# A change to a kernel

A Trainium2 kernel in Tile. Each change is traced through the code before it is run; then its result is given, and at the end why.

## The inputs

From the reference program:

~~~python
D_MODEL = 1024
BATCH = 1
SEQ = 1024
DEPTH = 1
N_Q_HEADS = 8
N_KV_HEADS = 2
HEAD_DIM = 64
WINDOW = 128
ATTN_BLOCK = WINDOW
ROPE_THETA = 10000.0
MLSTM_HEADS = 4
MLSTM_HEAD_DIM = 128
MLSTM_CHUNK = 64
CONV_WIDTH = 4
D_FF = -(-8 * D_MODEL // (3 * 256)) * 256
NORM_EPS = 1e-6
ATTN_Q_WIDTH = N_Q_HEADS * HEAD_DIM
ATTN_KV_WIDTH = N_KV_HEADS * HEAD_DIM
MLSTM_WIDTH = MLSTM_HEADS * MLSTM_HEAD_DIM
IN_SPLIT_SIZES = (ATTN_Q_WIDTH, ATTN_KV_WIDTH, ATTN_KV_WIDTH,
                  MLSTM_WIDTH, MLSTM_WIDTH, MLSTM_WIDTH, MLSTM_WIDTH,
                  MLSTM_HEADS, MLSTM_HEADS, D_MODEL, D_MODEL)
IN_WIDTH = sum(IN_SPLIT_SIZES)
RET_HEADS = 8
DSA_HEADS = 8
RET_WIDTH = RET_HEADS * HEAD_DIM
DSA_WIDTH = DSA_HEADS * HEAD_DIM
MIX_WIDTH = RET_WIDTH + DSA_WIDTH
IDX_HEADS = 8
IDX_DIM = 64
TOPK_MAX = 256
RET_CHUNK = 128
Q_BLOCK = 128
D_FF_2 = 2816
CONV_WIDTH_2 = 3
EPS = 1e-6
_drawn_inputs = setup_inputs
def setup_inputs(seed=0):
    out = dict(first_inputs(seed))
    for name, value in second_inputs(seed + 1).items():
        if name != "x":
            out[name + "_2"] = value
    return out
def setup_inputs(seed=0):
    import zlib
    import numpy as np
    out = dict(_drawn_inputs(seed))
    spreads = {}
    factors = {'conv_b': 8.0,
     'attn_sinks': 7.722,
     'mix_norm_post_2': 4.027,
     'ffn_norm_pre_2': 3.753,
     'ffn_norm_post_2': 5.511,
     'conv_b_2': 7.57}
    for name, (base, spread) in spreads.items():
        noise = np.random.default_rng([zlib.crc32(name.encode()), seed]).standard_normal(out[name].shape)
        drawn = base * np.exp(spread * noise) if base else spread * noise
        out[name] = __import__('jax').numpy.asarray(drawn.astype(out[name].dtype))
    for name, factor in factors.items():
        out[name] = (out[name] * factor).astype(out[name].dtype)
    return out
~~~

## The kernel

This version passes the check below. Parts that the changes do not touch are left out, as marked.

~~~python
import itertools
import math
from contextlib import ExitStack
import numpy as np
import concourse.bass as bass
from concourse import mybir
F32 = mybir.dt.float32
F32R = mybir.dt.float32r
BF16 = mybir.dt.bfloat16
I32 = mybir.dt.int32
AF = mybir.ActivationFunctionType
ALU = mybir.AluOpType
AX = mybir.AxisListType
P = 128
S = 1024
D = 1024
NT = S // P
KT = D // P
NF = 22
EPS = 1e-6
HALF = 512
# ... lines 22 to 29 left out
KAPPA = 0.25 / math.sqrt(128.0)
# ... lines 31 to 37 left out
_rest = 2 * math.pi
for _i in range(5):
    _p = math.floor(_rest * 2.0 ** (5 + 8 * _i)) / 2.0 ** (5 + 8 * _i) if _i < 4 else float(np.float32(_rest))
    TWO_PI.append(_p)
# ... lines 42 to 47 left out
class Steps:
    def __init__(self):
        self.now, self.due, self.quota = 0, {}, 0.0
    def at(self, lag, fn, early=False):
        self.due.setdefault((self.now + lag, early), []).append(fn)
    def run(self, early=False):
        for fn in self.due.pop((self.now, early), []):
            fn()
class Builder:
    def __init__(self, tc, I, out, dbg=None):
        self.tc, self.nc, self.I, self.out, self.dbg = tc, tc.nc, I, out, dbg or {}
    def pool(self, es, name, bufs=1, space=None):
        kw = dict(name=name, bufs=bufs, reuse_waits="tile")
        if space is not None:
            kw["space"] = space
        return es.enter_context(self.tc.tile_pool(**kw))
    def setup(self, es):
        nc = self.nc
        self.big = self.pool(es, "big", 3)
        self.wp = self.pool(es, "wp")
        self.cp = self.pool(es, "cp")
        self.rows = self.pool(es, "rows", 3)
        self.psp = es.enter_context(self.tc.tile_pool(name="psp", bufs=8, space=bass.MemoryType.PSUM))
        self.dram = es.enter_context(self.tc.tile_pool(name="dram", bufs=1, space=bass.MemoryType.DRAM))
        self.ident = self.cp.tile([P, P], F32, name="ident")
# ... lines 73 to 79 stand in the diff
        nc.sync.dma_start(self.ccol, self.I["c"])
        self.mhalf = self.cp.tile([P, 8], F32, name="mhalf")
        nc.vector.memset(self.mhalf, -0.5)
        self.zeros = self.cp.tile([P, 8], F32, name="zeros")
        nc.vector.memset(self.zeros, 0.0)
    def ps(self):
        return self.psp.tile([P, 512], F32, tag="pa", bufs=3, name="pa")
    def pd(self):
        return self.psp.tile([P, 512], F32, tag="pd", bufs=4, name="pd")
    def bigtile(self, shape, dt):
        return self.big.tile(shape, dt, tag="big", name="big")
    def mm3(self, ps, lh, ll, rh, rl, start, stop):
        mm = self.nc.tensor.matmul
        mm(ps, lh, rh, start=start, stop=False)
        mm(ps, lh, rl, start=False, stop=False)
        mm(ps, ll, rh, start=False, stop=stop)
    def row(self, src):
        t = self.rows.tile([P, D], F32, tag="row", name="row")
        self.nc.sync.dma_start(t, src.partition_broadcast(P))
        return t
    def rstd(self, pool, ssum, n, width, eps=EPS):
        nc = self.nc
        v = pool.tile([P, width], F32, tag="rs_v", bufs=8, name="rs_v")
        nc.vector.tensor_scalar(v, ssum, 1.0 / n, eps, op0=ALU.mult, op1=ALU.add)
# ... lines 104 to 127 stand in the diff
        W = {("o", i): w for i, w in enumerate(w0)}
        src = lambda kind, i: self.I["wu"][UNITS[names.get(kind, kind)] + i]
        grow, arow, shift = rows
# ... lines 131 to 136 stand in the diff
                slot()
                steps.run()
                steps.now += 1
        def load(tb, x):
            xin = pool.tile([P, D], F32, tag="xin", bufs=2, name="xin")
            nc.sync.dma_start(xin, x[tb * P : (tb + 1) * P, :])
            return xin
        def square(x, ss):
            junk = pool.tile([P, D], BF16, tag="junk", bufs=1, name="junk")
# ... lines 146 to 167 stand in the diff
            c = slice(u * 256, (u + 1) * 256)
            nc.vector.tensor_mul(mix[:, tb, c], ps[:, :256], grow[:, c])
# ... lines 170 to 184 stand in the diff
        for tb, ps in held.items():
            part(0, tb, ps)
        first = [tb for tb in (5, 6, 7, 0, 1, 2, 3, 4) if tb not in held] if held else list(range(NT))
# ... lines 188 to 194 stand in the diff
        hidden, acc = {}, []
        rows2 = rows2()
        def gate_up(f):
            w = W["gu", f]
            prev, pss, cs = [None, None], {}, {}
            def convolve(h, j, ps):
                col = j * NF + f
                wc = [self.cols[:, C_CONV2W + i * 2 * NF + col : C_CONV2W + i * 2 * NF + col + 1] for i in range(3)]
                bc = self.cols[:, C_CONV2B + col : C_CONV2B + col + 1]
                raw = pool.tile([P, 2 + HALF], F32, tag=f"raw{j}", bufs=2, name="craw")
                if h == 0:
                    nc.gpsimd.memset(raw[:, 0:2], 0.0)
                else:
                    nc.gpsimd.tensor_copy(raw[:, 0:2], prev[j][:, HALF : HALF + 2])
                prev[j] = raw
                nc.scalar.activation(raw[:, 2:], ps, AF.Copy)
                cv = cs[j] = pool.tile([P, HALF], F32, tag=f"cv{j}", bufs=2, name="cv")
                nc.scalar.activation(cv, ps, AF.Identity, scale=wc[2], bias=bc)
                nc.vector.scalar_tensor_tensor(cv, raw[:, 1 : 1 + HALF], wc[1], cv, op0=ALU.mult, op1=ALU.add)
                nc.vector.scalar_tensor_tensor(cv, raw[:, 0:HALF], wc[0], cv, op0=ALU.mult, op1=ALU.add)
            def product(h):
                if f not in hidden:
                    hidden[f] = hid_tile([P, 2, S])
                hi, lo = (hidden[f][:, i, h * HALF : (h + 1) * HALF] for i in range(2))
                g, u = (cs[0], cs[1]) if conv else (pss[0], pss[1])
                sg = pool.tile([P, HALF], F32, tag="sg", bufs=2, name="sg")
                nc.scalar.activation(sg, g, AF.Silu)
                nc.vector.tensor_mul(sg, sg, u)
                nc.scalar.activation(hi, sg, AF.Copy)
                nc.gpsimd.tensor_tensor(out=lo, in0=sg, in1=hi.bitcast(F32), op=ALU.subtract)
            def slot(h, j, half):
                if half == 0:
                    pss[j] = self.pd()
                for k in range(4 * half, 4 * half + 4):
                    c = slice(k * 256 + j * P, k * 256 + (j + 1) * P)
                    self.mm3(pss[j], w[0][:, c], w[1][:, c], mid[h][:, 0, k, :], mid[h][:, 1, k, :], k == 0, k == KT - 1)
                if half:
                    if conv:
                        convolve(h, j, pss[j])
                    if j:
                        product(h)
            return [lambda h=h, j=j, half=half: slot(h, j, half) for h in range(2) for j in range(2) for half in range(2)]
        def down(gs, tb, c):
            if not acc:
                acc.append(self.bigtile([P, NT, D], F32))
            ps = self.pd()
            fs = [2 * g + i for g in gs for i in range(2)]
            tok = slice(tb * P, (tb + 1) * P)
            for n, f in enumerate(fs):
                w = W["dn", f // 2]
                cw = slice(f % 2 * D + c * 512, f % 2 * D + (c + 1) * 512)
                self.mm3(ps, hidden[f][:, 0, tok], hidden[f][:, 1, tok], w[0][:, cw], w[1][:, cw], n == 0, n == len(fs) - 1)
            a = acc[0][:, tb, c * 512 : (c + 1) * 512]
            if gs[0] == 0:
                nc.vector.tensor_copy(a, ps)
            else:
                nc.vector.tensor_add(a, a, ps)
# ... lines 252 to 270 stand in the diff
        for g in range(G - 1 if ahead is None else G - 2):
            n = min(NF, 2 * g + 3)
# ... lines 273 to 279 stand in the diff
            for tb in range(NT):
# ... lines 281 to 287 stand in the diff
                ss = column("ss2", 2)
                halves = [slice(c * 512, (c + 1) * 512) for c in range(2)]
                ys = []
                for c, h in enumerate(halves):
                    down((g,), tb, c)
                    square(a[:, h], ss[:, c : c + 1])
                    y = pool.tile([P, HALF], F32, tag="sg", bufs=2, name="sg")
                    nc.gpsimd.tensor_tensor(out=y, in0=a[:, h], in1=rows2[0][:, h], op=ALU.mult)
                    ys.append(y)
                st = column("ss")
                nc.vector.tensor_add(st, ss[:, 0:1], ss[:, 1:2])
                r = self.rstd(pool, st, D, 1)
                for y, h in zip(ys, halves):
                    nc.vector.scalar_tensor_tensor(x[:, h], y, r, x[:, h], op0=ALU.mult, op1=ALU.add)
                    nc.sync.dma_start(x_dst[tb * P :, h], x[:, h])
            run([lambda tb=tb: slot(tb) for tb in range(NT - 1)] + [end])
# ... lines 304 to 324 stand in the diff
        lead = [lambda tb=tb: fn(tb, self.tok_major(nxt, tb, *W[unit], 256)) for tb in range(NT)]
        for i, tb in enumerate(range(n, NT)):
            slots += [lambda tb=tb: second(tb), lead[i]]
        slots += lead[NT - n :]
        k = NT - n + 2 * n
        at = {0: lambda: fetch("dn", G - 1, (1, 2, 2, 3)), 4: lambda: fetch(*unit, (k - 4, k - 4, k - 3, k - 3)),
              k + 3: lambda: fetch(*then, range(4, 8))}
        run([(lambda i=i, s=s: (at.get(i, int)(), s())) for i, s in enumerate(slots)])
        assert not steps.due
        return nxt, W[then]
    def column_sums(self, acc):
        pss = [self.pd() for _ in range(2)]
        for k in range(KT):
            self.nc.tensor.matmul(pss[k // 4][:, k % 4 * P : (k % 4 + 1) * P], acc[:, k * P : (k + 1) * P], self.ones, start=True, stop=True)
        return pss
    def ada_rest(self, j):
        nc = self.nc
        tile = lambda: self.rows.tile([P, D], F32, tag="row", name="row")
        g = (R_GPOSTM, None, R_GPREF, R_GPOSTF)[j]
        c0 = D * (2 + j)
        acc = tile()
        nc.gpsimd.memset(acc, 0.0)
        nc.sync.dma_start(acc[0:1, :], self.I["b_ada"][:, c0 : c0 + D])
        raws = []
        for k in range(KT + 1):
            if k < KT:
                raws.append(tile())
                nc.sync.dma_start(raws[k], self.I["w_ada"][k * P : (k + 1) * P, c0 : c0 + D])
# ... lines 353 to 369 stand in the diff
        nc, I = self.nc, self.I
        xt = self.bigtile([P, KT, S], F32)
        stg = [self.bigtile([P, 4, 2048], F32) for _ in range(2)]
        acc = pool.tile([P, 2048], F32, name="ada_acc")
        ss = pool.tile([P, NT], F32, name="n1_ss")
        eps = pool.tile([P, 1], F32, name="n1_eps")
        nc.gpsimd.memset(eps, EPS)
        nc.gpsimd.memset(acc, 0.0)
        xs = []
        ada = lambda k: nc.sync.dma_start(stg[k // 4][:, k % 4, :], I["w_ada"][k * P : (k + 1) * P, 0:2048])
        for tb in range(NT):
            xin = pool.tile([P, D], F32, tag="xin", bufs=6, name="xin")
            nc.sync.dma_start(xin, I["x"][tb * P : (tb + 1) * P, :])
            xs.append(xin)
            if tb == 5:
                self.load_rope(gp)
                nc.sync.dma_start(acc[0:1, :], I["b_ada"][:, 0:2048])
            if tb >= 5:
                ada(tb - 5)
        for k in range(3, KT):
            ada(k)
        def stat(tb):
            junk = pool.tile([P, D], BF16, tag="junk", bufs=1, name="junk")
            m = ss[:, tb : tb + 1]
            nc.scalar.activation(junk, xs[tb], AF.Square, scale=D ** -0.5, accum_out=m)
            nc.gpsimd.tensor_tensor(out=m, in0=m, in1=eps, op=ALU.add)
            nc.gpsimd.tensor_tensor(out=m, in0=m, in1=self.mhalf[:, 0:1], op=ALU.pow)
        def scale(tb):
            nc.scalar.activation(xs[tb], xs[tb], AF.Copy, scale=ss[:, tb : tb + 1])
        def turn(tb):
            for g in range(2):
                ps = self.ps()
                for k in range(4):
                    kt = g * 4 + k
                    nc.tensor.transpose(ps[:, k * P : (k + 1) * P], xs[tb][:, kt * P : (kt + 1) * P], self.ident)
                nc.scalar.activation(xt[:, g * 4 : g * 4 + 4, tb * P : (tb + 1) * P], ps.rearrange("p (k t) -> p k t", k=4), AF.Copy)
        pipeline(NT, [stat, scale, turn])
        rope_rest = self.rope_tables(pool)
        halves = [slice(0, D), slice(D, 2 * D)]
        for k in range(KT):
            for c in halves if k == KT - 1 else (slice(0, 2 * D),):
                nc.vector.scalar_tensor_tensor(acc[:, c], stg[k // 4][:, k % 4, c], self.ccol[:, k : k + 1], acc[:, c], op0=ALU.mult, op1=ALU.add)
        ab = gp.tile([P, 2, KT], F32, name="n1_ab")
        for i in range(2):
            pss = self.column_sums(acc[:, halves[i]])
            for q, ps in enumerate(pss):
                c = slice(q * 4, q * 4 + 4)
                src = ps.rearrange("p (k t) -> p k t", k=4)[:, :, 0]
                if i == 0:
                    nc.vector.tensor_copy(ab[:, 1, c], src)
                else:
                    nc.vector.scalar_tensor_tensor(ab[:, 0, c], src, 1.0, self.cols[:, C_GPREM + q * 4 : C_GPREM + q * 4 + 4], op0=ALU.add, op1=ALU.mult)
        rope_rest()
        return xt, ab
    def modulate(self, xt, ab, big, h, k):
        nc = self.nc
        src = xt[:, k, h * HALF : (h + 1) * HALF]
        a, b = ab[:, 0, k : k + 1], ab[:, 1, k : k + 1]
        nc.vector.tensor_scalar(src, src, a, b, op0=ALU.mult, op1=ALU.add)
        hi = big[:, 0, k, :]
        nc.scalar.activation(hi, src, AF.Copy)
        return lambda: nc.vector.tensor_tensor(out=big[:, 1, k, :], in0=src, in1=hi.bitcast(F32), op=ALU.subtract)
    def tok_major(self, bigs, tb, wh, wl, n):
        big, tok = bigs[tb // 4], slice(tb % 4 * P, (tb % 4 + 1) * P)
        ps = self.pd()
        for k in range(KT):
            w = slice(k * n, (k + 1) * n)
            self.mm3(ps[:, :n], big[:, 0, k, tok], big[:, 1, k, tok], wh[:, w], wl[:, w], k == 0, k == KT - 1)
        return ps
    def weights_later(self, steps, src, lags, n=2048, lo_engine=None, dst=None):
        nc = self.nc
        raw = self.wp.tile([P, n], F32, tag="raw", bufs=1, name="raw")
        nc.sync.dma_start(raw, src)
        w = []
        m = n // len(lags)
        def piece(i):
            if i == 0:
                for tag in ("whi", "wlo"):
                    w.append(dst([P, n]) if dst else self.wp.tile([P, n], F32R, tag=tag, bufs=2, name=tag))
            c = slice(i * m, (i + 1) * m)
            nc.scalar.activation(w[0][:, c], raw[:, c], AF.Copy)
            (lo_engine or nc.gpsimd).tensor_tensor(out=w[1][:, c], in0=raw[:, c], in1=w[0][:, c].bitcast(F32), op=ALU.subtract)
        for i, lag in enumerate(lags):
            steps.at(lag, lambda i=i: piece(i), early=True)
# ... lines 454 to 481 left out
        for h, dst in enumerate(dsts):
            nc.scalar.activation(
                dst[:, :, tb * P : (tb + 1) * P], ps[:, h * 256 : (h + 1) * 256].rearrange("p (v t) -> p v t", t=P), AF.Copy)
    def split_heads(self, src):
        nc = self.nc
        st = self.t2k("qs", F32R)
# ... lines 488 to 492 left out
    def stack_heads(self, st, dst, dve=False):
        nc = self.nc
        ps = self.ps()
# ... lines 496 to 506 left out
    def rope_tables(self, tmp):
# ... lines 508 to 515 left out
        for scale in (4096.0, 1.0):
# ... lines 517 to 520 left out
        cs = self.rows.tile([P, 2, NT, 64], F32, tag="row", name="cs1")
# ... lines 522 to 536 left out
    def swa_keys(self, steps, kt, va, gates):
        nc = self.nc
        def project(tb, ps):
# ... lines 540 to 542 left out
            st = self.t2k("ks", F32R)
# ... lines 544 to 546 left out
    def swa_unit(self, steps, g, kt, va):
        nc = self.nc
        sink, nsink = self.sinks[:, g * 4 : (g + 1) * 4], self.nsinks[:, g * 4 : (g + 1) * 4]
        def project(tb, ps):
# ... lines 551 to 556 left out
            def turn():
                it["qt"] = self.t2k("qt", F32R)
                self.stack_heads(it["q"], it["qt"])
# ... lines 560 to 582 left out
            def scale():
                den = it["den"]
                nc.vector.reciprocal(den, den)
                for a in range(2):
                    s = it["s"][a][:, : 2 * n].rearrange("p (j t) -> p j t", j=2)
                    nc.gpsimd.tensor_tensor(out=s, in0=s, in1=den[:, 2 * a : 2 * a + 2, None].to_broadcast([P, 2, n]), op=ALU.mult)
# ... lines 589 to 607 left out
            def finish():
                yt = self.t1k("yt")
                nc.scalar.activation(yt, it["y"][:, :256], AF.Copy)
                nc.sync.dma_start(self.ya[:, 2 * g : 2 * g + 2, tb * P : (tb + 1) * P], yt.rearrange("p (j t) -> p j t", j=2))
# ... lines 612 to 619 left out
    def mlstm_gates(self, gates, pool):
# ... lines 621 to 624 left out
        for kind, dst in enumerate((ig, f)):
# ... lines 626 to 632 left out
        nc.scalar.activation(e, e, AF.Exp, scale=-1.0)
# ... lines 634 to 639 left out
        nc.scalar.activation(e, e, AF.Ln, bias=1.0)
# ... lines 641 to 675 left out
        for c in range(2):
# ... lines 677 to 679 left out
            src = ps.rearrange("p (t k r) -> p t k r", t=4, k=4)
# ... lines 681 to 683 left out
        ps = self.ps()
# ... lines 685 to 688 left out
    def mlstm_units(self, pool, p):
        nc = self.nc
        big = self.bigtile([P, 8 * S], F32)
# ... lines 692 to 694 left out
        def conv(w, j, h, ps):
# ... lines 696 to 711 left out
        st = {"qk": qk, "tho": tho}
        def values(tb, ps):
            if tb == 0:
                st["v1"] = pool().tile([P, NT, 2, 130], F32, tag="v1", bufs=1, name="v1")
# ... lines 716 to 720 left out
    def mlstm_pair(self, steps, pool, p, st):
# ... lines 722 to 724 left out
        sts, kws, nums, ys = {}, {}, {}, {}
# ... lines 726 to 794 left out
        def finish(h, c):
            num, (mv, fac) = nums[h], ys[h]
            if c == 0:
                ys[h, "p"] = [self.ps(), self.ps()]
            pys = ys[h, "p"]
            y = self.t1k("lny")
            for j in range(2):
                nc.vector.tensor_scalar(y[:, j * P : (j + 1) * P], num[:, c, j, 0:128], mv[:, c, j, 0:1], fac[:, c, j : j + 1],
                                        op0=ALU.subtract, op1=ALU.mult)
            nc.vector.scalar_tensor_tensor(y, tho[:, h * 4 + c, :], 1.0, y, op0=ALU.add, op1=ALU.mult)
            def turn():
                for j in range(2):
                    nc.tensor.transpose(pys[j][:, c * P : (c + 1) * P], y[:, j * P : (j + 1) * P], self.ident)
                if c == 3:
                    for j in range(2):
                        yt = self.t2k("lnt")
                        hd = 2 * p + j
                        nc.vector.tensor_scalar(yt, pys[j], self.cols[:, C_NORMW + hd : C_NORMW + hd + 1], 0.5, op0=ALU.mult, op1=ALU.mult)
                        nc.sync.dma_start(self.ym[:, hd, h * HALF : (h + 1) * HALF], yt)
            steps.at(1, turn)
# ... lines 815 to 825 left out
        self.nc.scalar.activation(tg, ps, AF.Tanh, scale=0.5)
# ... lines 827 to 829 left out
        raw = self.rows.tile([P, S], F32, tag="row", name="yraw")
# ... lines 831 to 833 left out
    def merge_unit(self, steps, out, u):
        nc = self.nc
        ts = {}
        def fetch(j, h):
            f, tok = 2 * u + j, slice(h * HALF, (h + 1) * HALF)
            ts[j, h] = []
            for b in range(2):
                tg = self.mx.tile([P, HALF], F32, tag=f"mtg{b}", bufs=3 - b, name="mtg")
                nc.sync.dma_start(tg, (self.tga, self.tgm)[b][:, f, tok])
                ts[j, h].append(tg)
# ... lines 844 to 862 left out
    def block1_mixer(self):
# ... lines 864 to 870 left out
        steps = Steps()
        seq = [("qa", 0), ("qa", 1)]
# ... lines 873 to 886 left out
        with ExitStack() as es:
# ... lines 888 to 923 left out
                    pss = [self.pd() if h == 0 else self.psp.tile([P, 512], F32, tag="py", bufs=1, name="py") if q == 3 else self.ps() for q in range(4)]
# ... lines 925 to 935 left out
            for i, (name, u) in enumerate(seq):
# ... lines 937 to 964 left out
                else:
                    if name[:4] == "pair":
                        fn, pace = (lambda j, h, ps: conv(u, j, h, ps)), 0.38
                    else:
# ... lines 969 to 979 left out
                        fn, pace = (lambda j, h, ps: self.branch_gate((self.tga, self.tgm)[p], u, j, h, ps)), 0.38
# ... lines 981 to 1004 left out
    def load_block1_consts(self, pool):
        nc, I = self.nc, self.I
# ... lines 1007 to 1026 left out
    def load_block2_consts(self, pool):
        nc, I = self.nc, self.I
# ... lines 1029 to 1037 left out
    def index_unit(self, steps, kit):
        nc = self.nc
        def project(tb, ps):
# ... lines 1041 to 1044 left out
            st = self.t2k("ks", F32R)
# ... lines 1046 to 1048 left out
    def index_scores(self, steps, u, kit, qring, isc):
        nc = self.nc
        def project(tb, ps):
# ... lines 1052 to 1055 left out
            def scores(h):
                hd = 4 * u + h
                rl = self.rows.tile([P, S], F32, tag="row", name="rl")
# ... lines 1059 to 1063 left out
                sg = self.wsgn[:, tb, hd : hd + 1]
# ... lines 1065 to 1076 left out
    def top_k(self, isc):
# ... lines 1078 to 1087 left out
        for i, tb in enumerate(tbs):
# ... lines 1089 to 1126 left out
        lo, hi, up = (tile(k, I32) for k in ("lo", "hi", "up"))
        lo, hi, ua = lo[:, a0:], hi[:, a0:], up[:, a0:]
        nc.vector.tensor_scalar(lo, ta, 0xFFFF, None, op0=ALU.bitwise_and)
        nc.vector.tensor_scalar(lo, lo, 1.0, None, op0=ALU.add)
        nc.vector.tensor_scalar(hi, ta, 16, 0xFFFF, op0=ALU.logical_shift_right, op1=ALU.bitwise_and)
        nc.vector.tensor_scalar(ua, lo, 16, None, op0=ALU.logical_shift_right)
        nc.vector.tensor_tensor(out=hi, in0=hi, in1=ua, op=ALU.add)
        nc.vector.tensor_scalar(lo, lo, 0xFFFF, None, op0=ALU.bitwise_and)
        nc.vector.scalar_tensor_tensor(ua, hi, 16, lo, op0=ALU.logical_shift_left, op1=ALU.bitwise_or)
# ... lines 1136 to 1148 left out
        for i, tb in reversed(list(enumerate(tbs))):
# ... lines 1150 to 1152 left out
            eq = self.rows.tile([P, S], F32, tag="row", name="tk_eq")
            cum = self.rows.tile([P, S], F32, tag="row", name="tk_cum")
# ... lines 1155 to 1166 left out
    def retention_units(self, steps, g):
        nc = self.nc
        big = self.bigtile([P, 8 * S], F32)
# ... lines 1170 to 1176 left out
        def turn(v, dst, tb):
            ps = self.ps()
            for j in range(2):
                nc.tensor.transpose(ps[:, j * P : (j + 1) * P], v[:, j * P : (j + 1) * P], self.ident)
            nc.scalar.activation(dst[:, :, tb * P : (tb + 1) * P], ps[:, :256].rearrange("p (j t) -> p j t", j=2), AF.Copy)
# ... lines 1182 to 1192 left out
        def gates(tb, ps):
# ... lines 1194 to 1207 left out
            st = self.t2k("rst")
            steps.at(1, scores)
            steps.at(3, lambda: outputs(tb, gt, st.rearrange("p (j e c) -> p j e c", j=2, e=2)))
        def outputs(tb, gt, st):
# ... lines 1212 to 1214 left out
            for j in range(2):
                if tb:
                    nc.tensor.matmul(po[:, j * P : (j + 1) * P], qT[:, j, tok], R[:, j * P : (j + 1) * P], start=True, stop=False, skip_group_check=True)
                for e in range(2):
                    c0 = j * P + e * 64
                    nc.tensor.matmul(po[:, c0 : c0 + 64], st[:, j, e, :], rv[:, tb, c0 : c0 + 64], start=tb == 0, stop=True, skip_group_check=True)
            if tb < NT - 1:
# ... lines 1222 to 1226 left out
                gv = gtab.rearrange("p j d -> p (j d)")
# ... lines 1228 to 1237 left out
            ss = self.mx.tile([P, 4], F32, tag="rss", bufs=2, name="rss")
# ... lines 1239 to 1247 left out
        def finish(tb, o):
            ps = self.ps()
            for j in range(2):
                nc.tensor.transpose(ps[:, j * P : (j + 1) * P], o[:, j * P : (j + 1) * P], self.ident)
            yt = self.t1k("ryt")
            nc.scalar.activation(yt, ps[:, :256], AF.Copy)
            nc.sync.dma_start(self.ret[:, 2 * g : 2 * g + 2, tb * P : (tb + 1) * P], yt.rearrange("p (j t) -> p j t", j=2))
# ... lines 1255 to 1260 left out
    def sparse_load(self, steps, k, qts, lags, dve=False):
        res = {}
        def load(tb, qt, lags):
            q, st = [], {}
            def fetch():
                q.append(self.rows.tile([P, 512], F32, tag="row", name="daq"))
                self.nc.sync.dma_start(q[0], self.aq[tb * P : (tb + 1) * P, :])
            def split(c):
                st[c] = self.split_heads(q[0][:, c * 256 : (c + 1) * 256])
            steps.at(lags[0], fetch)
            for c in range(2):
                steps.at(lags[1 + 2 * c], lambda c=c: split(c))
                steps.at(lags[2 + 2 * c], lambda c=c: self.stack_heads(st[c], qt[:, c * 512 : (c + 1) * 512], dve))
        for i, tb in enumerate((NT - 1 - k, k)):
# ... lines 1275 to 1277 left out
    def sparse_pair(self, steps, k, qts, sring, pring, isc, out):
# ... lines 1279 to 1304 left out
        def scale(s, den):
            nc.vector.reciprocal(den, den)
            o = 0
            for i, tb in enumerate(tbs):
                n = (tb + 1) * P
                nc.gpsimd.tensor_tensor(out=s[:, o : o + n], in0=s[:, o : o + n], in1=den[:, i : i + 1].to_broadcast([P, n]), op=ALU.mult)
                o += n
        def turn(h, s):
            pt = pts[h] = next(pring)
            for c, c0 in enumerate(range(0, NT + 1, 4)):
                m = min(4, NT + 1 - c0)
                ps = self.ps()
                for b in range(m):
                    nc.tensor.transpose(ps[:, b * P : (b + 1) * P], s[:, (c0 + b) * P : (c0 + b + 1) * P], self.ident)
                dst = pt[:, c0 * P : (c0 + m) * P]
                if c == 1:
                    nc.vector.tensor_copy(dst, ps[:, : m * P])
                else:
                    nc.scalar.activation(dst, ps[:, : m * P], AF.Copy)
# ... lines 1324 to 1326 left out
                    pos[tb] = self.psp.tile([P, 512], F32, tag="py", bufs=1, name="py") if tb == tbs[0] else self.pd()
# ... lines 1328 to 1337 left out
        def finish(tb):
            src = pos[tb].rearrange("p (k t) -> p k t", k=4)
            tok = slice(tb % 4 * P, (tb % 4 + 1) * P)
            hi = out[tb // 4][:, 0, 4:8, tok]
            nc.scalar.activation(hi, src, AF.Copy)
            nc.vector.tensor_sub(out[tb // 4][:, 1, 4:8, tok], src, hi.bitcast(F32))
        return head
    def block2_mixer(self, bigs, w):
# ... lines 1346 to 1348 left out
        with ExitStack() as es:
# ... lines 1350 to 1373 left out
            units = [("kx", 0), ("iq", 0), ("iq", 1), ("aq", 1)] + [(n, g) for g in range(2) for n in ("rq", "rk", "rv", "rg")]
            ret = None
            quota = 0
            for i, (name, g) in enumerate(units):
                tbs = range(2 if name == "iq" else 0, NT)
                m = len(tbs)
                if name == "kx":
                    fn = self.index_unit(steps, kit)
                elif name == "iq":
                    fn = self.index_scores(steps, g, kit, qring, isc)
                elif name == "aq":
                    fn = self.sparse_queries(g)
                else:
                    if name == "rq":
                        ret = self.retention_units(steps, g)
                    fn = ret[name]
                nxt = units[i + 1] if i + 1 < len(units) else ("wout2", 0)
                w2 = self.weights_later(steps, wu(*nxt), range(m - 4, m))
                for tb in tbs:
                    if name == "aq" and tb == 3:
                        topk = self.top_k(isc)
                    if (name, g) == ("rg", 1) and tb == 2:
                        out = [self.bigtile([P, 2, KT, HALF], F32R)]
                        load = lambda k, lags: self.sparse_load(steps, k, [out[k // 2][:, i, k % 2 * 2 : k % 2 * 2 + 2, :] for i in range(2)], lags, k > 0)
                        qts = load(0, ((1, 2, 4, 3, 5), (2, 3, 5, 5, 7)))
                    steps.run(early=True)
# ... lines 1400 to 1404 left out
                    fn(tb, self.tok_major(bigs, tb, *w, 256))
                    steps.run()
# ... lines 1407 to 1412 left out
            out.append(self.bigtile([P, 2, KT, HALF], F32R))
            def ret_part(i, eng):
                h, kt = divmod(i, 4)
                raw = self.rows.tile([P, HALF], F32, tag="row", name="rraw")
                nc.sync.dma_start(raw, self.ret[:, kt, h * HALF : (h + 1) * HALF])
                hi = out[h][:, 0, kt, :]
                nc.scalar.activation(hi, raw, AF.Copy)
                eng.tensor_tensor(out=out[h][:, 1, kt, :], in0=raw, in1=hi.bitcast(F32), op=ALU.subtract)
            for k in range(NT // 2):
                head = self.sparse_pair(steps, k, qts, sring, pring, isc, out)
                for h in range(8):
                    if h == 0 and k < NT // 2 - 1:
                        nxt = load(k + 1, ((0, 1, 3, 5, 7), (3, 4, 6, 8, 10)))
                    if (k, h) == (0, 2):
                        w2 = self.weights_later(steps, wu("wout2", 1), range(4, 8))
                    steps.run(early=True)
                    head(h)
                    steps.run()
# ... lines 1431 to 1433 left out
                qts = nxt
# ... lines 1435 to 1437 left out
            while steps.due:
                steps.run(early=True)
                if len(held) < 3:
                    held[len(held)] = self.tok_major(out, len(held), *w, 256)
                steps.run()
                steps.now += 1
        return out, held, (w, w2)
    def run(self):
        I = self.I
        vec = lambda i: self.row(I["rowvecs"][i : i + 1, :])
        mod = lambda i: self.row(self.modrow[i : i + 1, :])
        with ExitStack() as es:
            self.setup(es)
            x1 = self.dram.tile([S, D], F32, name="x1_d")
            x2 = self.dram.tile([S, D], F32, name="x2_d")
            x3 = self.dram.tile([S, D], F32, name="x3_d")
            self.aq = self.dram.tile([S, 512], F32, name="aq_d")
            ET = mybir.EngineType
            es.enter_context(self.tc.manual_schedule(engines={ET.PE, ET.DVE, ET.Activation, ET.Pool}))
            bigs, w0 = self.block1_mixer()
            with ExitStack() as es2:
                pool = self.pool(es2, "of1")
                def queries(tb, ps):
                    if tb == 0:
                        self.mx, self.rings = pool, (6, 0)
                        cs = self.rows.tile([P, 2, NT, 64], F32, tag="row", name="cs2")
# ... lines 1464 to 1470 stand in the diff
                pool = self.pool(es2, "of2")
                self.dense(pool, bigs, held, w0, {"o": "wout2", "gu": "gu2", "dn": "dn2"}, x2, x3, self.out,
                           (vec(R_MPOST2), vec(R_FPRE2), None), lambda: (vec(R_FPOST2), None), True)
INV_FREQ = (np.float64(10000.0) ** (-np.arange(32) / 32.0)).astype(np.float32)
def _unit(w, cols):
    w = w[:, cols]
    return np.ascontiguousarray(w.reshape(-1, P, w.shape[1]).transpose(1, 0, 2)).reshape(P, -1)
def _pairs(w, n, width=256):
    return [_unit(w, slice(i * width, (i + 1) * width)) for i in range(n)]
def _gate_up(g, u):
    return [_unit(np.concatenate([g[:, i * P : (i + 1) * P], u[:, i * P : (i + 1) * P]], 1), slice(None)) for i in range(NF)]
def _down(w):
    return [_unit(w[i * 256 : (i + 1) * 256], slice(None)) for i in range(NF // 2)]
def _unit_table():
    t, n = {}, 0
    for name, count in (("qa", 2), ("pair0", 4), ("pair1", 4), ("ga", 4), ("gm", 4), ("br", 4), ("wout", 4), ("gu", NF),
                        ("dn", NF // 2), ("kx", 1), ("iq", 2), ("aq", 2), ("rq", 2), ("rk", 2), ("rv", 2), ("rg", 2),
# ... lines 1488 to 1491 left out
UNITS = _unit_table()
def host_arrays(inp):
# ... lines 1494 to 1496 left out
    def add(name, units):
        assert UNITS[name] == sum(len(g) for g in groups)
        groups.append(units)
    w = a["w_in"][0]
    add("qa", _pairs(w[:, 0:512], 2))
    for p in range(2):
        add(f"pair{p}", [_unit(w, slice(768 + j * 512 + p * 256, 768 + j * 512 + (p + 1) * 256)) for j in range(4)])
# ... lines 1504 to 1506 left out
    add("br", [np.concatenate([x, y], 1) for x, y in zip(_pairs(wa, 4), _pairs(wm, 4))])
    add("wout", _pairs(a["w_out"][0], 4))
    add("gu", _gate_up(a["w_ffn_gate"][0], a["w_ffn_up"][0]))
    add("dn", _down(a["w_ffn_down"][0]))
    w2 = a["w_in_2"][0]
    kx = np.concatenate([w2[:, 3200:3264], w2[:, 2560:2624], w2[:, 3264:3272], w2[:, 2624:2688], np.zeros((D, 56), f)], 1)
    add("kx", [_unit(kx, slice(None))])
    add("iq", _pairs(w2[:, 2688:3200], 2))
    add("aq", _pairs(w2[:, 2048:2560], 2))
    for j, n in enumerate(("rq", "rk", "rv", "rg")):
# ... lines 1517 to 1523 left out
    o["wu0"] = _unit(np.concatenate([w[:, 512:768], w[:, 2816:2824]], 1), slice(None))
    o["x"] = a["x"][0]
    o["rowvecs"] = np.concatenate(
        [a["b_ada"][0].reshape(6, D)]
# ... lines 1528 to 1532 left out
    o["c"] = np.ascontiguousarray(a["c"][0].reshape(KT, P).T)
# ... lines 1534 to 1544 left out
    o["ident"] = np.eye(P, dtype=f)
# ... lines 1546 to 1574 left out
~~~

## The check

Each version is built for the chip and then run in the instruction-level simulator with its race detector on. The run must end, and the outputs must be finite and agree with the reference within bounds. A version can fail by a data race, a semaphore race, a deadlock, NaN or inf, wrong values, a read of memory that it has not written, or a refusal by the build. The simulator fills memory that was never written with NaN and refuses most reads of bytes that still belong to an earlier tile. Tile gives a tile its slot at its first write; tiles of one tag take their slots in the order in which the code first writes them, while other ready work may be reordered; a deadlock over slots is found when the kernel is built. The race detector takes semaphore waits and drains, with what follows from them, as order. Queue order serves between TensorE's matmuls and transposes, except in the row-tile case below; on another engine it does not order a compute instruction's write after an earlier compute instruction's read, whatever the distance. It also counts as data races, when nothing orders them, two engines on one PSUM bank and 32-partition quadrant, reads included; two matmuls from different row tiles of one tiling mode into one bank and quadrant; and two Pool instructions in which different Q7 cores both read or both write the same 16 partitions, the cores being counted from each operand's start partition. A wait on an engine's compute instruction covers its earlier compute instructions. Most reads of SBUF or PSUM bytes last written under another tensor's name are refused, padding included.

## Change 1, to the kernel above

~~~diff
--- before.py
+++ after.py
@@ -73,7 +73,6 @@
         nc.sync.dma_start(self.ident, self.I["ident"])
         self.cols = self.cp.tile([P, NCOLS], F32, name="cols")
         nc.sync.dma_start(self.cols, self.I["cols"])
-        self.shift_f = self.cp.tile([P, KT], F32, name="shift_f")
         self.ones = self.cp.tile([P, P], F32, name="ones")
         nc.vector.memset(self.ones, 1.0)
         self.ccol = self.cp.tile([P, KT], F32, name="ccol")
@@ -104,24 +103,16 @@
         r = pool.tile([P, width], F32, tag="rs_r", bufs=8, name="rs_r")
         nc.gpsimd.tensor_tensor(out=r, in0=v, in1=self.mhalf[:, :width], op=ALU.pow)
         return r
-    def transpose_split(self, x, c0, tbl, big, kt0, nkt, shift=None):
+    def transpose_split(self, x, tbl, big, kt0, nkt):
         nc = self.nc
         for g in range(0, nkt, 4):
-            n = min(4, nkt - g)
             ps = self.ps()
-            for k in range(n):
-                nc.tensor.transpose(ps[:, k * P : (k + 1) * P], x[:, c0 + (g + k) * P : c0 + (g + k + 1) * P], self.ident)
-            src = ps[:, : n * P].rearrange("p (k t) -> p k t", k=n)
-            hi = big[:, 0, kt0 + g : kt0 + g + n, tbl * P : (tbl + 1) * P]
-            lo = big[:, 1, kt0 + g : kt0 + g + n, tbl * P : (tbl + 1) * P]
-            if shift is None:
-                nc.scalar.activation(hi, src, AF.Copy)
-                nc.vector.tensor_sub(lo, src, hi.bitcast(F32))
-            else:
-                for k in range(n):
-                    col = shift[:, kt0 + g + k : kt0 + g + k + 1]
-                    nc.scalar.activation(hi[:, k], src[:, k], AF.Identity, bias=col)
-                    nc.vector.scalar_tensor_tensor(lo[:, k], src[:, k], col, hi[:, k].bitcast(F32), op0=ALU.add, op1=ALU.subtract)
+            for k in range(4):
+                nc.tensor.transpose(ps[:, k * P : (k + 1) * P], x[:, (g + k) * P : (g + k + 1) * P], self.ident)
+            src = ps.rearrange("p (k t) -> p k t", k=4)
+            hi, lo = (big[:, i, kt0 + g : kt0 + g + 4, tbl * P : (tbl + 1) * P] for i in range(2))
+            nc.scalar.activation(hi, src, AF.Copy)
+            nc.vector.tensor_sub(lo, src, hi.bitcast(F32))
     def dense(self, pool, bigs, held, w0, names, x_src, x_mid, x_dst, rows, rows2, conv, ahead=None):
         nc = self.nc
         steps = Steps()
@@ -131,6 +122,8 @@
         mid, nxt = [], []
         def fetch(kind, i, lags, **kw):
             W[kind, i] = self.weights_later(steps, src(kind, i), lags, **kw)
+        def after(lag, fn):
+            steps.at(math.ceil(lag), fn, early=lag != int(lag))
         def run(slots):
             for slot in slots:
                 steps.run(early=True)
@@ -146,22 +139,26 @@
             nc.scalar.activation(junk[:, : x.shape[1]], x, AF.Square, accum_out=ss)
         def column(tag, width=1):
             return pool.tile([P, width], F32, tag=tag, bufs=8, name=tag)
-        def residual(tb, y, r, xin, dst, nrow):
+        def residual(tb, y, r, xin, dst, row, shift, lags):
             ss = column("ss")
             def add():
-                nc.vector.scalar_tensor_tensor(xin, y, r, xin, op0=ALU.mult, op1=ALU.add)
-                nc.sync.dma_start(dst[tb * P : (tb + 1) * P, :], xin)
-                if nrow is not None:
-                    square(xin, ss)
-                    steps.at(0, scale)
-            def scale():
-                r2 = self.rstd(pool, ss, D, 1)
-                steps.at(1, lambda: nc.vector.scalar_tensor_tensor(y, xin, r2, nrow, op0=ALU.mult, op1=ALU.mult), early=True)
-            steps.at(1, add, early=True)
-        def turn(x, tb, dst, shift=None):
+                x = xin()
+                nc.vector.scalar_tensor_tensor(x, y, r, x, op0=ALU.mult, op1=ALU.add)
+                nc.sync.dma_start(dst[tb * P : (tb + 1) * P, :], x)
+                if row is not None:
+                    square(x, ss)
+                    after(lags[1], lambda: scale(x, self.rstd(pool, ss, D, 1)))
+            def scale(x, r2):
+                def apply():
+                    nc.vector.scalar_tensor_tensor(y, x, r2, row, op0=ALU.mult, op1=ALU.mult)
+                    if shift is not None:
+                        nc.gpsimd.tensor_tensor(out=y, in0=y, in1=shift, op=ALU.add)
+                after(lags[2], apply)
+            after(lags[0], add)
+        def turn(x, tb, dst):
             if tb % 4 == 0:
                 dst.append(self.bigtile([P, 2, KT, HALF], F32R))
-            self.transpose_split(x[:, tb, :], 0, tb % 4, dst[-1], 0, KT, shift)
+            self.transpose_split(x[:, tb, :], tb % 4, dst[-1], 0, KT)
         mix = self.bigtile([P, NT, D], F32)
         sss = pool.tile([P, NT, 4], F32, name="mss")
         def part(u, tb, ps):
@@ -170,15 +167,18 @@
             square(ps[:, :256], sss[:, tb, u : u + 1])
         def proj(u, tb):
             def slot():
-                xin = load(tb, x_src) if u == 3 else None
                 part(u, tb, self.tok_major(bigs, tb, *W["o", u], 256))
                 if u == 3:
+                    xin = load(tb, x_src)
                     ss = column("ss")
                     nc.vector.reduce_sum(ss, sss[:, tb, :], axis=AX.X)
-                    residual(tb, mix[:, tb, :], self.rstd(pool, ss, D, 1), xin, x_mid, arow)
-                    if tb % 4 == 3:
+                    residual(tb, mix[:, tb, :], self.rstd(pool, ss, D, 1), lambda: xin, x_mid, arow, shift, (1, 1, 0.5))
+                    if tb == 3:
                         for i in range(4):
-                            steps.at(i + 1, lambda t=tb - 3 + i: turn(mix, t, mid, shift), early=True)
+                            after(2 * i + 0.5, lambda t=i: turn(mix, t, mid))
+                    if tb == 7:
+                        for i in range(4):
+                            after((i if shift is None else 2 * i) + 0.5, lambda t=4 + i: turn(mix, t, mid))
             return slot
         def hid_tile(shape):
             return pool.tile(shape, F32R, tag="hid", bufs=3 if conv else 4, name="hid")
@@ -188,7 +188,7 @@
         slots = [(0, tb) for tb in first] + [(1, tb) for tb in range(NT)]
         slots += [(2, 0), (2, 1), (3, 0), (3, 1)] + [(u, tb) for tb in range(2, NT) for u in (2, 3)]
         calls = {(1, 0): lambda: fetch("o", 2, (1, 2, 3, 4)), (1, 5): lambda: fetch("o", 3, (3, 3, 4, 4)),
-                 (3, 1): lambda: fetch("gu", 0, (4, 5, 6, 7), dst=hid_tile)}
+                 (3, 1): lambda: fetch("gu", 0, (4, 5, 6, 7), dst=hid_tile), (2, 6): lambda: fetch("gu", 1, (4, 5, 6, 7))}
         if ("o", 1) not in W:
             calls[0, 0] = lambda: fetch("o", 1, range(4, 8))
         run([(lambda s=s: (calls.get(s, int)(), proj(*s)())) for s in slots])
@@ -252,19 +252,20 @@
         def both(gs, tb):
             for c in range(2):
                 down(gs, tb, c)
-        def finish(tb, xin, nrow):
+        def finish(tb, xin, row):
             a = acc[0][:, tb, :]
             ss = column("ss")
             square(a, ss)
-            r = self.rstd(pool, ss, D, 1)
-            nc.gpsimd.tensor_tensor(out=a, in0=a, in1=rows2[0], op=ALU.mult)
-            residual(tb, a, r, xin, x_dst, nrow)
-        def units(seq, after):
+            def scale():
+                r = self.rstd(pool, ss, D, 1)
+                nc.gpsimd.tensor_tensor(out=a, in0=a, in1=rows2[0], op=ALU.mult)
+                residual(tb, a, r, xin, x_dst, row, None, (1, 1, 1))
+            after(1, scale)
+        def units(seq, nxt_unit):
             for i, (kind, n) in enumerate(seq):
-                u = (seq + after)[i + 1 : i + 2]
                 slots = gate_up(n) if kind == "gu" else [lambda tb=tb: both((n,), tb) for tb in range(NT)]
-                if u:
-                    fetch(*u[0], range(4, 8))
+                if (kind, n) != ("gu", 0):
+                    fetch(*(seq + [nxt_unit])[i + 1], range(4, 8))
                 run(slots)
         seq, ready = [], 0
         G = NF // 2
@@ -273,7 +274,13 @@
             seq += [("gu", f) for f in range(ready, n)] + [("dn", g)]
             ready = n
         seq += [("gu", f) for f in range(ready, NF)]
-        units(seq, [("dn", G - 1 if ahead is None else G - 2)])
+        if not conv:
+            a, b = gate_up(0), gate_up(1)
+            run(a[:4] + b[:4] + a[4:])
+            fetch("gu", 2, range(4))
+            run(b[4:])
+            seq = seq[2:]
+        units(seq, ("dn", G - 1 if ahead is None else G - 2))
         if ahead is None:
             g = G - 1
             xs = self.bigtile([P, NT, D], F32)
@@ -281,7 +288,7 @@
                 nc.sync.dma_start(xs[:, tb, :], x_mid[tb * P : (tb + 1) * P, :])
             def slot(tb):
                 both((g,), tb)
-                finish(tb, xs[:, tb, :], None)
+                finish(tb, lambda: xs[:, tb, :], None)
             def end():
                 tb = NT - 1
                 a, x = acc[0][:, tb, :], xs[:, tb, :]
@@ -304,21 +311,18 @@
             return None, None
         g = (G - 2, G - 1)
         (unit, then), fn = ahead
+        def end(tb):
+            xin = []
+            steps.at(1, lambda: xin.append(load(tb, x_mid)), early=True)
+            finish(tb, lambda: xin[0], rows2[1])
+            after(5.5, lambda: turn(acc[0], tb, nxt))
         def merged(tb, c):
-            if c == 0:
-                xins[tb] = load(tb, x_mid)
             down(g, tb, c)
             if c:
-                finish(tb, xins[tb], rows2[1])
-                turn_later(tb)
+                end(tb)
         def second(tb):
-            xin = load(tb, x_mid)
             both(g[1:], tb)
-            finish(tb, xin, rows2[1])
-            turn_later(tb)
-        def turn_later(tb):
-            steps.at(5 if tb >= 5 else 4, lambda: turn(acc[0], tb, nxt), early=True)
-        xins = {}
+            end(tb)
         n = 5
         slots = [lambda tb=tb: both(g[:1], tb) for tb in range(n, NT)]
         slots += [lambda tb=tb, c=c: merged(tb, c) for tb in range(n) for c in range(2)]
@@ -353,17 +357,17 @@
             if k:
                 nc.vector.scalar_tensor_tensor(acc, raws[k - 1], self.ccol[:, k - 1 : k], acc, op0=ALU.mult, op1=ALU.add)
                 yield
-        if g is None:
-            for q, ps in enumerate(self.column_sums(acc)):
-                nc.scalar.activation(self.shift_f[:, q * 4 : q * 4 + 4], ps.rearrange("p (k t) -> p k t", k=4)[:, :, 0], AF.Copy)
-            return
-        gv = tile()
-        nc.sync.dma_start(gv[0:1, :], self.I["rowvecs"][g : g + 1, :])
+        if g is not None:
+            gv = tile()
+            nc.sync.dma_start(gv[0:1, :], self.I["rowvecs"][g : g + 1, :])
         for c in range(2):
             cs = slice(c * 512, (c + 1) * 512)
             ps = self.pd()
             nc.tensor.matmul(ps, self.ones, acc[:, cs], start=True, stop=True)
-            nc.vector.scalar_tensor_tensor(acc[0:1, cs], ps[0:1, :], 1.0 if j == 2 else 0.0, gv[0:1, cs], op0=ALU.add, op1=ALU.mult)
+            if g is None:
+                nc.vector.tensor_copy(acc[0:1, cs], ps[0:1, :])
+            else:
+                nc.vector.scalar_tensor_tensor(acc[0:1, cs], ps[0:1, :], 1.0 if j == 2 else 0.0, gv[0:1, cs], op0=ALU.add, op1=ALU.mult)
             yield
         nc.sync.dma_start(self.modrow[j : j + 1, :], acc[0:1, :])
     def first_norm(self, pool, gp):
@@ -1464,7 +1468,7 @@
                         self.nc.sync.dma_start(cs, I["cossin2"])
                         self.cos, self.sin = cs[:, 0], cs[:, 1]
                     self.sparse_queries(0)(tb, ps)
-                bigs, w0 = self.dense(pool, bigs, {}, w0, {"o": "wout", "gu": "gu", "dn": "dn"}, I["x"], x1, x2, (mod(0), mod(2), self.shift_f),
+                bigs, w0 = self.dense(pool, bigs, {}, w0, {"o": "wout", "gu": "gu", "dn": "dn"}, I["x"], x1, x2, (mod(0), mod(2), mod(1)),
                                       lambda: (mod(3), vec(R_MPRE2)), False, ((("aq", 0), ("kx", 0)), queries))
             bigs, held, w0 = self.block2_mixer(bigs, w0)
             with ExitStack() as es2:
~~~

### Trace

1. Hunks in order.
 - `setup`: `shift_f` goes.
 - `transpose_split`: fixed groups of 4, no shift; PSUM tag `pa`.
 - `after(lag, fn)` is added; a fractional lag rounds up and runs early, a whole lag runs late.
 - `residual`: takes `xin` as a callable, plus a row, a shift and lags; a Pool add of `shift` is new.
 - `proj`: `load` moves after the matmuls; turns get new lags.
 - `calls`: `fetch("gu", 1, ...)` at (2, 6).
 - `finish`: `scale` is deferred by one step; `units` skips the fetch in gu 0.
 - `seq`: gu 0 and gu 1 are interleaved when not `conv`.
 - Last down unit with `ahead is None`: `finish` gets a lambda.
 - `ahead` path: `end(tb)` loads one step later and turns at 5.5.
 - `ada_rest(1)`: writes `modrow[1]`.
 - `run`: `mod(1)` is a third row.

2. `ada_rest(1)`. `gv` is created and read only when `g is not None`. For j=1 the code runs `matmul(ps, self.ones, acc[:, cs])` and `tensor_copy(acc[0:1, cs], ps[0:1, :])`: VectorE reads PSUM, legal, fp32. The sum over partitions includes the bias row, so `modrow[1]` holds the same shift as before. The generator now yields twice more for j=1. Its driver is among the left-out lines, so nothing is concluded from that.

3. Projection steps, first dense, counted from slot 0. Slots 0-7 are u=0, 8-15 are u=1, then (3,0)=18, (3,1)=19, (3,2)=21, (3,3)=23, (2,6)=28, (3,7)=31. For tb=0: add 19 late, scale 20 late, apply 21 early, turn 24 early. For tb=3: add 24, scale 25, apply 26 early, turn 30 early. For tb=7: add 32, scale 33, apply 34 early, turn 38 early. Does the first half of `mid` exist at step 32? Turns 0-3 run at 24, 26, 28, 30: yes. `mid[1]` is read by `a[4:]` from step 40 and its turns run at 32, 34, 36, 38: closed. With `shift is None` the last turn is at 35 relative to the same base of 31, and h=1 starts four slots after the run: closed.

4. Slots of `big`: `mid[0]` is first written at 24, after `bigs[0]` is last read at 23; `mid[1]` at 32, after 31. `xin` with 2 buffers: loads at 18, 19, 21, 23; tb=0's last use is 21 early, before the load at 21. Closed.

5. Weights. gu 1 is fetched at 28, with pieces at 32-35. Its `whi` slot was held by o 2, last read at (2,7)=30. `raw` was last read for gu 0 at 26. `b[:4]` starts at 36, after the last piece. gu 2 has pieces at 44-47 in o 3's slot while `b[4:]` reads gu 1. Then `seq[2:]` starts at gu 2 and fetches gu 3. In the conv case gu 0 skips its fetch, because gu 1 is already there. The four `hid` slots hold two weight tiles, `hidden[0]` and `hidden[1]`: closed.

6. Rows, 3 buffers. `mod(0)`, `mod(2)` and `mod(1)` fill all three. `rows2()` is called after step 31: `mod(3)` can take `grow`'s slot. `vec(R_MPRE2)` needs a slot whose last reader is tb=7's apply at 34, traced later. Could that be a cycle? The apply needs the add and `rstd`, no DMA that follows the row load; `rows2[1]` is read much later. The load simply waits. The Pool add reads `y` and `shift` in SBUF at partition 0, legal for Pool, and its order behind the DVE write is a dependency that Tile tracks.

7. `ahead` path, slots from 0. `merged` with c=1 falls at 4, 6, 8, 10, 12; `second` at 13, 15, 17; leads at 14, 16, 18, 19 to 23. For an end at s: load s+1 early, scale s+1 late, add s+2, scale s+3, apply s+4 late, turn s+6 early. Turns are at 10, 12, 14, 16, 18, 19, 21, 23 early. Lead 3 at 19 follows turn 16; lead 6 at 22 follows 21; lead 7 at 23 follows the early turn of 23. tb=5's load at 14 early waits for tb=3's apply at 14 late, which does not need it. The final `assert not steps.due` holds, since the last turn is at 23 of 24 slots.

8. `ahead is None`, the second block's tail. The list is `[... slot(tb) ... for tb in range(NT - 1)] + [end]`: eight slots, steps 0-7 relative. `slot(tb)` calls `finish(tb, lambda: xs[:, tb, :], None)`. There `after(1, scale)` is a whole lag, so it runs late at tb+1. `scale` calls `residual(..., (1, 1, 1))`, and `after(lags[0], add)` puts the add late at tb+2. For tb=0: scale 1, add 2. For tb=5: scale 6, add 7 late, which the last trip of `run` executes. For tb=6: scale 7 late, add 8 late.

9. Does anything run step 8? `run` does `steps.run(early=True)`, `slot()`, `steps.run()`, `steps.now += 1` per slot and then ends; `load` is defined right after it, so there is no drain. The line after this run is `return None, None`; the assertion on `steps.due` is only on the other path. `steps = Steps()` is local to `dense`. In the old text the add for tb=6 was at lag 1, early, of step 7, and ran.

10. What the lost add did: `scalar_tensor_tensor(x, y, r, x, ...)` and `dma_start(dst[tb * P : ...], x)` with `dst = x_dst = self.out`. Rows 768 to 895 of the output are written nowhere else: `end` starts at `tb * P` with tb=7, and tb=0 to 5 store their own blocks. Memory never written holds NaN in the simulator, so 128 output rows are not finite. No instruction reads those bytes, so no read refusal precedes it.

11. Weighing. The doubtful places (row slots, early loads, left-out driver) close or stay unseen. The missing store for tb=6 is certain on every schedule. The forecast is a run that ends, with NaN in output rows 768-895.

Verdict before the run: it produces NaN or inf (chance of passing: 4 in 100).

### Result

The version produced NaN or inf.

~~~text
output 0 (1, 1024, 1024): relative error nan (under 2e-2 is asked for); farthest at (0, 768, 0): nan for 0.9393731355667114; 131072 of 1048576 elements are not finite
~~~

## Trying a fix

Steps 8 to 10 found it: the message's first bad element (0, 768, 0) starts block tb=6, and its 131072 non-finite elements are that block's 128 rows of 1024. The repair can supply step 8; one empty slot after `end` keeps the new lags.

~~~diff
--- before.py
+++ after.py
@@ -308,5 +308,5 @@
                     nc.vector.scalar_tensor_tensor(x[:, h], y, r, x[:, h], op0=ALU.mult, op1=ALU.add)
                     nc.sync.dma_start(x_dst[tb * P :, h], x[:, h])
-            run([lambda tb=tb: slot(tb) for tb in range(NT - 1)] + [end])
+            run([lambda tb=tb: slot(tb) for tb in range(NT - 1)] + [end, int])
             return None, None
         g = (G - 2, G - 1)
~~~

The empty slot `int` makes `run` reach step 8, whose late pass issues the add and the store of tb=6; the scale of tb=6 has already run late in step 7. Nothing else is due later, and no tile is added. The remaining risk is a wrong value or a race that the NaN hid; the message shows every other row finite and a completed run, so that risk is small. Chance of passing: 93 in 100.

The patched version passed the check.

The run confirms the cure, though not on a chip: `int` gives `run` a ninth trip, whose late pass issues the add and store of tb=6. All of the change stays, and the patch writes no wait of its own. `steps.run()` directly after that `run(...)` would also do. The message calls (0, 768, 0) "farthest", not first, and counts non-finite elements without naming rows. The patch is one hunk, so it was tested alone.

## Why change 1 failed

Work queued on a step counter is emitted only if a pass of `steps.run` reaches its step; this follows from the code of `Steps.run` and `run`. Before the change `finish` called `residual` directly, so one lag lay between the slot and its add, and the trip of `end` covered it. The assertion on `steps.due` stands only on the other path and could not catch the second lag.

A chip would be harmed too: the store is missing from the failing program, so the rows keep whatever the buffer held; that they are NaN belongs to the simulator (not run on a chip).

The trace in hindsight. The forecast was right, and steps 8 to 10 decided it. One side remark of step 5 is false: for g=0, `n = min(NF, 2 * g + 3)` is 3, so `seq[2:]` is gu 2 followed by dn 0, and the gu 2 run fetches dn 0, not gu 3; the forecast does not rest on it. On the rest the recount agrees: (3,3)=23, (3,7)=31, last turn at 38 with the shift and, relative to the same base of 31, 35 without, turns at 10 to 23 on the `ahead` path, and 128 rows. Step 2 left the driver of `ada_rest` open because it is not printed. The count of non-finite elements is exactly one block's, the block that was never stored, so no other row came out NaN or inf, and the build and the run ended. The patched version keeps those other lines and passed, which settles the doubts of steps 2 and 6 as far as the check goes.

To carry over. When a change adds a deferral to work queued on a step counter, add up the lags of the last items and compare them with the number of trips left, above all on a path that returns without a drain or an assertion that the queue is empty.
